# Rescheduling of the FFN input operands, early gate evacuation and weight sums around the first gate/up pairs

A Trainium2 kernel in Tile, reviewed for correctness before it was run.

## The reference

~~~python
import math
import jax, jax.numpy as jnp
from jax import lax
import numpy as np
D_MODEL = 1024
BATCH = 1
SEQ = 1024
DEPTH = 1
HEAD_DIM = 64
BLOCK = 128
A_Q_HEADS = 16
A_KV_HEADS = 2
A_GROUP = A_Q_HEADS // A_KV_HEADS
A_WINDOW = 128
B_PATTERNS = ((128, 1), (512, 4), (2048, 16))
B_HEADS_PER_GROUP = 8
B_HEADS = B_HEADS_PER_GROUP * len(B_PATTERNS)
A_Q_W = A_Q_HEADS * HEAD_DIM
A_KV_W = A_KV_HEADS * HEAD_DIM
B_W = B_HEADS * HEAD_DIM
B_OUT_W = B_HEADS_PER_GROUP * HEAD_DIM
IN_W = A_Q_W + 2 * A_KV_W + 3 * B_W + 2 * D_MODEL
D_FF = -(-8 * D_MODEL // (3 * 256)) * 256
ROPE_THETA = 10000.0
LN_EPS = 1e-5
DEEPNORM_ALPHA = (2 * DEPTH) ** 0.25
DEEPNORM_BETA = (8 * DEPTH) ** -0.25
NEG_INF = -1e30
kernel_name = "hybrid_swa_sink_dilated_gated_deepnorm_adaln"
def layer_norm(x, g, b):
    xf = x.astype(jnp.float32)
    mu = jnp.mean(xf, axis=-1, keepdims=True)
    xc = xf - mu
    var = jnp.mean(xc * xc, axis=-1, keepdims=True)
    y = xc * lax.rsqrt(var + LN_EPS)
    return (y * g.astype(jnp.float32) + b.astype(jnp.float32)).astype(x.dtype)
def rope(x, positions):
    half = HEAD_DIM // 2
    inv = ROPE_THETA ** (-jnp.arange(half, dtype=jnp.float32) / half)
    ang = positions.astype(jnp.float32)[..., None] * inv
    cos = jnp.cos(ang)[:, :, None, :]
    sin = jnp.sin(ang)[:, :, None, :]
    xf = x.astype(jnp.float32)
    x1, x2 = xf[..., :half], xf[..., half:]
    out = jnp.concatenate([x1 * cos - x2 * sin, x2 * cos + x1 * sin], axis=-1)
    return out.astype(x.dtype)
def banded_window_attention(q, k, v, n_back, sink=None):
    N, T, Hkv, G, dh = q.shape
    nblk = -(-T // BLOCK)
    pad = nblk * BLOCK - T
    qp = jnp.pad(q, ((0, 0), (0, pad), (0, 0), (0, 0), (0, 0)))
    kp = jnp.pad(k, ((0, 0), (BLOCK, pad), (0, 0), (0, 0)))
    vp = jnp.pad(v, ((0, 0), (BLOCK, pad), (0, 0), (0, 0)))
    qb = qp.reshape(N, nblk, BLOCK, Hkv, G, dh)
    kb = kp.reshape(N, nblk + 1, BLOCK, Hkv, dh)
    vb = vp.reshape(N, nblk + 1, BLOCK, Hkv, dh)
    kw = jnp.concatenate([kb[:, :-1], kb[:, 1:]], axis=2)
    vw = jnp.concatenate([vb[:, :-1], vb[:, 1:]], axis=2)
    s = jnp.einsum('nbqhgd,nbkhd->nbhgqk', qb, kw,
                   preferred_element_type=jnp.float32) * (dh ** -0.5)
    qi = jnp.arange(BLOCK)[:, None]
    ki = jnp.arange(2 * BLOCK)[None, :]
    dist = qi + BLOCK - ki
    kpos = jnp.arange(nblk)[:, None, None] * BLOCK + ki[None] - BLOCK
    mask = (dist >= 0) & (dist <= n_back) & (kpos >= 0)
    s = jnp.where(mask[None, :, None, None], s, NEG_INF)
    m = jnp.max(s, axis=-1)
    if sink is not None:
        sk = sink.astype(jnp.float32).reshape(Hkv, G)[None, None, :, :, None]
        m = jnp.maximum(m, sk)
    p = jnp.exp(s - m[..., None])
    denom = jnp.sum(p, axis=-1)
    if sink is not None:
        denom = denom + jnp.exp(sk - m)
    o = jnp.einsum('nbhgqk,nbkhd->nbqhgd', p, vw.astype(jnp.float32))
    denom_t = jnp.moveaxis(denom, -1, 2)
    o = o / denom_t[..., None]
    lse = jnp.moveaxis(m, -1, 2) + jnp.log(denom_t)
    o = o.reshape(N, nblk * BLOCK, Hkv, G, dh)[:, :T]
    lse = lse.reshape(N, nblk * BLOCK, Hkv, G)[:, :T]
    return o.astype(q.dtype), lse
def dilated_attention(q, k, v, window, dilation):
    Bn, T, H, dh = q.shape
    r = dilation
    tsub = -(-T // r)
    pad = tsub * r - T
    def to_strided(t):
        t = jnp.pad(t, ((0, 0), (0, pad), (0, 0), (0, 0)))
        return t.reshape(Bn, tsub, r, H, dh).transpose(0, 2, 1, 3, 4).reshape(Bn * r, tsub, H, dh)
    o, lse = banded_window_attention(to_strided(q)[:, :, :, None], to_strided(k), to_strided(v),
                                     window // r)
    o = o[:, :, :, 0].reshape(Bn, r, tsub, H, dh).transpose(0, 2, 1, 3, 4).reshape(Bn, tsub * r, H, dh)[:, :T]
    lse = lse[:, :, :, 0].reshape(Bn, r, tsub, H).transpose(0, 2, 1, 3).reshape(Bn, tsub * r, H)[:, :T]
    return o, lse
def mixer(u, positions, w_in, sinks, w_branch_a, w_branch_b, w_o):
    Bn, T, _ = u.shape
    proj = jnp.einsum('btd,de->bte', u, w_in)
    sizes = [A_Q_W, A_KV_W, A_KV_W, B_W, B_W, B_W, D_MODEL]
    offs, acc = [], 0
    for s_ in sizes:
        acc += s_
        offs.append(acc)
    qa, ka, va, qb, kb, vb, ga, gb = jnp.split(proj, offs, axis=-1)
    qa = rope(qa.reshape(Bn, T, A_Q_HEADS, HEAD_DIM), positions).reshape(Bn, T, A_KV_HEADS, A_GROUP, HEAD_DIM)
    ka = rope(ka.reshape(Bn, T, A_KV_HEADS, HEAD_DIM), positions)
    va = va.reshape(Bn, T, A_KV_HEADS, HEAD_DIM)
    oa, _ = banded_window_attention(qa, ka, va, A_WINDOW - 1, sinks)
    ya = jnp.einsum('bte,ed->btd', oa.reshape(Bn, T, A_Q_W), w_branch_a)
    qb = rope(qb.reshape(Bn, T, B_HEADS, HEAD_DIM), positions)
    kb = rope(kb.reshape(Bn, T, B_HEADS, HEAD_DIM), positions)
    vb = vb.reshape(Bn, T, B_HEADS, HEAD_DIM)
    outs, lses = [], []
    for g, (window, dil) in enumerate(B_PATTERNS):
        sl = slice(g * B_HEADS_PER_GROUP, (g + 1) * B_HEADS_PER_GROUP)
        o_g, l_g = dilated_attention(qb[:, :, sl], kb[:, :, sl], vb[:, :, sl], window, dil)
        outs.append(o_g)
        lses.append(l_g)
    o_all = jnp.stack(outs).astype(jnp.float32)
    wts = jax.nn.softmax(jnp.stack(lses), axis=0)
    ob = jnp.sum(wts[..., None] * o_all, axis=0).astype(u.dtype)
    yb = jnp.einsum('bte,ed->btd', ob.reshape(Bn, T, B_OUT_W), w_branch_b)
    merged = jax.nn.sigmoid(ga) * ya + jax.nn.sigmoid(gb) * yb
    return jnp.einsum('btd,de->bte', merged, w_o)
def swiglu(u, w_gate_up, w_down):
    h = jnp.einsum('btd,df->btf', u, w_gate_up)
    hg, hu = jnp.split(h, 2, axis=-1)
    return jnp.einsum('btf,fd->btd', jax.nn.silu(hg) * hu, w_down)
def setup_inputs(seed: int = 0) -> dict:
    key = jax.random.key(seed)
    ks = jax.random.split(key, 20)
    f32 = jnp.float32
    nrm = lambda k, shape, scale: jax.random.normal(k, shape, f32) * scale
    x = jax.random.normal(ks[0], (BATCH, SEQ, D_MODEL), f32)
    c = jax.random.normal(ks[1], (BATCH, D_MODEL), f32)
    offset = jax.random.randint(ks[2], (BATCH, 1), 0, 1024, dtype=jnp.int32)
    positions = offset + jnp.arange(SEQ, dtype=jnp.int32)[None, :]
    return {
        "x": x,
        "c": c,
        "positions": positions,
        "w_ada": nrm(ks[3], (DEPTH, D_MODEL, 6 * D_MODEL), 0.1 * D_MODEL ** -0.5),
        "b_ada": nrm(ks[4], (DEPTH, 6 * D_MODEL), 0.01),
        "w_in": nrm(ks[5], (DEPTH, D_MODEL, IN_W), D_MODEL ** -0.5),
        "sinks": nrm(ks[6], (DEPTH, A_Q_HEADS), 1.0),
        "w_branch_a": nrm(ks[7], (DEPTH, A_Q_W, D_MODEL), A_Q_W ** -0.5),
        "w_branch_b": nrm(ks[8], (DEPTH, B_OUT_W, D_MODEL), B_OUT_W ** -0.5),
        "w_o": nrm(ks[9], (DEPTH, D_MODEL, D_MODEL), DEEPNORM_BETA * D_MODEL ** -0.5),
        "ln1_g": 1.0 + nrm(ks[10], (DEPTH, D_MODEL), 0.02),
        "ln1_b": nrm(ks[11], (DEPTH, D_MODEL), 0.02),
        "w_gate_up": nrm(ks[12], (DEPTH, D_MODEL, 2 * D_FF), D_MODEL ** -0.5),
        "w_down": nrm(ks[13], (DEPTH, D_FF, D_MODEL), DEEPNORM_BETA * D_FF ** -0.5),
        "ln2_g": 1.0 + nrm(ks[14], (DEPTH, D_MODEL), 0.02),
        "ln2_b": nrm(ks[15], (DEPTH, D_MODEL), 0.02),
    }
def reference(x, c, positions, w_ada, b_ada, w_in, sinks, w_branch_a, w_branch_b, w_o,
              ln1_g, ln1_b, w_gate_up, w_down, ln2_g, ln2_b):
    c_act = jax.nn.silu(c)
    for l in range(DEPTH):
        mod = (jnp.einsum('bd,de->be', c_act, w_ada[l]) + b_ada[l])[:, None, :]
        shift_m, scale_m, gate_m, shift_f, scale_f, gate_f = jnp.split(mod, 6, axis=-1)
        u = x * (1.0 + scale_m) + shift_m
        y = mixer(u, positions, w_in[l], sinks[l], w_branch_a[l], w_branch_b[l], w_o[l])
        x = layer_norm(DEEPNORM_ALPHA * x + (1.0 + gate_m) * y, ln1_g[l], ln1_b[l])
        u = x * (1.0 + scale_f) + shift_f
        y = swiglu(u, w_gate_up[l], w_down[l])
        x = layer_norm(DEEPNORM_ALPHA * x + (1.0 + gate_f) * y, ln2_g[l], ln2_b[l])
    return x
_drawn_inputs = setup_inputs
def setup_inputs(seed=0):
    import zlib
    import numpy as np
    out = dict(_drawn_inputs(seed))
    spreads = {}
    factors = {'b_ada': 7.675,
     'sinks': 8.0,
     'ln1_g': 2.804,
     'ln1_b': 2.72,
     'ln2_g': 2.873,
     'ln2_b': 2.865}
    for name, (base, spread) in spreads.items():
        noise = np.random.default_rng([zlib.crc32(name.encode()), seed]).standard_normal(out[name].shape)
        drawn = base * np.exp(spread * noise) if base else spread * noise
        out[name] = __import__('jax').numpy.asarray(drawn.astype(out[name].dtype))
    for name, factor in factors.items():
        out[name] = (out[name] * factor).astype(out[name].dtype)
    return out
~~~

## The kernel before

This version passed the check below.

Parts that the change does not touch are left out, as marked.

~~~python
import math
from contextlib import ExitStack
import numpy as np
import concourse.bass as bass
import concourse.tile as tile
from concourse import mybir
from concourse._compat import with_exitstack
F32 = mybir.dt.float32
F32R = mybir.dt.float32r
I32 = mybir.dt.int32
AF = mybir.ActivationFunctionType
OP = mybir.AluOpType
PSUM = bass.MemoryType.PSUM
DRAM = bass.MemoryType.DRAM
P = 128
T = 1024
D = 1024
KC = D // P
HD = 64
NB = T // P
TH = T // 2
A_PAIRS = 8
B_PAIRS = 4
B_DIL = (1, 4, 16)
D_FF = 2816
NF = D_FF // P
ALPHA = 2.0 ** 0.25
EPS = 1e-5
NEG = -1e30
QS = HD ** -0.5
TWO_PI = (6.28125, 0.0019350051879882812, 3.0199159819567866e-07)
PI_F = 3.1415925
ROUND = 12582912.0
SWAP16 = [(i + 16) % 32 for i in range(32)]
class Weights:
    def __init__(self, nc, pool, raw_bufs=3):
        self.nc, self.pool, self.ahead = nc, pool, raw_bufs
        self.jobs, self.raws, self.done, self.sent, self.used = [], {}, [], 0, 0
        self.limit, self.scaled = None, set()
    def add(self, src, kh, scale=None, dest=None):
        self.jobs.append((src, kh, scale, dest))
    def send(self):
        while self.sent < min(len(self.jobs) if self.limit is None else self.limit, len(self.done) + self.ahead):
            raw = self.pool.tile([P, 512], F32, name="w_raw", tag="w_raw", bufs=self.ahead)
            self.nc.sync.dma_start(raw, self.jobs[self.sent][0])
            self.raws[self.sent] = raw
            self.sent += 1
    def scale(self, i):
        scale = self.jobs[i][2]
        if scale is not None and i not in self.scaled:
            self.nc.gpsimd.tensor_tensor(self.raws[i], self.raws[i], scale(), op=OP.mult)
            self.scaled.add(i)
    def step(self):
        i = len(self.done)
        if i >= (len(self.jobs) if self.limit is None else self.limit):
            return
        self.send()
        self.scale(i)
        _, kh, _, dest = self.jobs[i]
        raw = self.raws.pop(i)
        if dest is None:
            hi, lo = [self.pool.tile([P, 512], F32R, name=s, tag=s, bufs=4) for s in ("w_hi", "w_lo")]
        else:
            hi, lo = dest()
        self.nc.scalar.activation(hi, raw, AF.Copy)
        self.nc.vector.tensor_tensor(lo, raw, hi, op=OP.subtract)
        self.done.append((hi, lo, kh))
        self.send()
    def prepare(self, pieces):
        while len(self.done) < min(self.used + pieces, len(self.jobs)):
            self.step()
    def take(self, pieces):
# ... lines 73 to 79 left out
def decoder_layer(ctx: ExitStack, tc: tile.TileContext, I, out, dbg=None):
    nc = tc.nc
    dbg = dbg or {}
    const = ctx.enter_context(tc.tile_pool(name="const", bufs=1))
    wpool = ctx.enter_context(tc.tile_pool(name="wpool", bufs=2))
    bigu = ctx.enter_context(tc.tile_pool(name="bigu", bufs=8))
    dram = ctx.enter_context(tc.tile_pool(name="dram", bufs=1, space=DRAM))
    ctx.enter_context(tc.manual_schedule())
    c_raw = const.tile([P, KC], F32, name="c_raw")
    nc.sync.dma_start(c_raw, I["c"])
    b_pp = const.tile([P, 48], F32, name="b_pp")
    ident = const.tile([P, P], F32, name="ident")
    ones = const.tile([P, P], F32, name="ones")
    nc.vector.memset(ones, 1.0)
    def split(hi, lo, src):
        nc.scalar.activation(hi, src, AF.Copy)
        nc.vector.tensor_tensor(lo, src, hi, op=OP.subtract)
    c_act = const.tile([P, KC], F32, name="c_act")
    nc.scalar.activation(c_act, c_raw, AF.Exp, scale=-1.0)
# ... lines 99 to 101 left out
    def wide(name, pool, halves=(0, 1)):
        ts = {(s, t, k): pool.tile([P, 4, TH], F32R, name=f"{name}{s}{t}{k}", tag="big")
# ... lines 104 to 112 left out
    EARLY = 3
# ... lines 114 to 129 left out
    for i in range(len(steps)):
        g = 8 if i == 0 else i + 1
        if g in gate_of and i != 7:
            order.append(("g", g))
        if i == 0:
            order.append(("b", bridge))
        order.append(("w", i))
    for kind, i in order:
        if kind == "b" or (kind == "g" and i not in (*made_early, bridge)):
            add_chunk(I["w_in"][gate_of[i]], 2, 4)
        elif kind == "w":
            b, dc = steps[i]
            add_chunk(branch_w[b][dc], 1, 4)
    late, wd_t, pools = {}, {}, {"bigu": bigu}
    def pair_dest(store, key, pool, name):
        def dest():
            if key not in store:
                store[key] = [pools[pool(key)].tile([P, 2, D], F32R, name=name, tag="big"), 0]
# ... lines 148 to 151 left out
    for eh in range(2):
        for kp in range(4):
            add_chunk(I["w_o"][eh, kp], 2, 1, lambda eh=eh: gates[2][:, eh * 512:(eh + 1) * 512],
                      pair_dest(late, kp, lambda kp: "low", "o_hl") if eh else None)
    ws.limit = len(ws.jobs)
    groups = [2, 3, 4, 3, 3, 3, 4]
    down_pool = lambda f: "low" if sum(f >= e for e in np.cumsum(groups)) % 2 else "bigu"
# ... lines 159 to 164 left out
    tab = ph1.enter_context(tc.tile_pool(name="tab", bufs=1, side="right"))
    ps_pj = ph1.enter_context(tc.tile_pool(name="ps_pj", bufs=2, space=PSUM))
    ps_s = ph1.enter_context(tc.tile_pool(name="ps_s", bufs=2, space=PSUM))
    ps_t = ph1.enter_context(tc.tile_pool(name="ps_t", bufs=2, space=PSUM))
    ps_o = ph1.enter_context(tc.tile_pool(name="ps_o", bufs=2, space=PSUM))
    cos_t = tab.tile([P, T], F32, name="cos_t")
    sin_t = tab.tile([P, T], F32, name="sin_t")
    mask = tab.tile([P, 3, P], F32, name="mask")
    mask_c = tab.tile([P, P], F32, name="mask_c")
    sinks = tab.tile([P, 16], F32, name="sinks")
    nsinks = tab.tile([P, 16], F32, name="nsinks")
    freq = tab.tile([P, 3], F32, name="freq")
    oa_d = dram.tile([A_PAIRS, P, T], F32, name="oa_d")
    ob_d = dram.tile([B_PAIRS, P, T], F32, name="ob_d")
    ga_d = dram.tile([KC, P, T], F32, name="ga_d")
    st_d = dram.tile([B_PAIRS, 3, 2, 2, T], F32, name="st_d")
    wt_d = dram.tile([B_PAIRS, 3, 2, T], F32, name="wt_d")
    wa_d = dram.tile([A_PAIRS, 2, T], F32, name="wa_d")
    h_d = dram.tile([NF, P, T], F32, name="h_d")
    early = {}
    early_src = [*range(EARLY), 46 + early_gate_dc]
    NE = len(early_src)
    with tc.tile_pool(name="pro", bufs=2) as pro:
        wa_t, xt_t, raw_t, early_w, mod_t, low_t = {}, {}, {}, {}, {}, {}
        def fetch(j):
            wa_t[j] = pro.tile([P, 2, D], F32, name="wa", bufs=4)
            xt_t[j] = pro.tile([P, T], F32, name="xt", bufs=4)
# ... lines 192 to 199 left out
        def fetch_early(e):
            raw_t[e] = pro.tile([P, T], F32, name="e_raw", bufs=NE)
# ... lines 202 to 209 left out
        diag = pro.tile([P, KC, P], F32, name="diag", bufs=1)
# ... lines 211 to 214 left out
        c_all = pro.tile([P, D], F32, name="c_all", bufs=1)
        pc = [ps_t.tile([P, TH], F32, name="pt") for _ in range(2)]
        def keep_warm(n):
            junk = ps_o.tile([P, TH], F32, name="po")
# ... lines 219 to 225 left out
        def ada_sum(j):
            raw = pro.tile([P, 2], F32, name="mod_raw", bufs=2)
            mod_t[j] = mod = pro.tile([P, 2], F32, name="mod", bufs=3)
# ... lines 229 to 233 left out
        def modulate(j):
            mod = mod_t.pop(j)
            ut = pro.tile([P, T], F32, name="ut", bufs=2)
            for t in range(2):
                if t == 0 or j in (0, KC - 1):
                    s = slice(t * TH, (t + 1) * TH if j in (0, KC - 1) else T)
                    nc.scalar.activation(ut[:, s], xt_t[j][:, s], AF.Identity, bias=mod[:, 0:1], scale=mod[:, 1:2])
                nc.scalar.activation(u(0, t, j), ut[:, t * TH:(t + 1) * TH], AF.Copy)
            low_t[j] = ut
        def low_parts(j):
            ut = low_t.pop(j)
            for t in range(2):
                nc.vector.tensor_tensor(u(1, t, j), ut[:, t * TH:(t + 1) * TH], u(0, t, j), op=OP.subtract)
        def first_macs(j):
            todo = [(e, k) for e in range(NE) if j >= early_from[e] for k in ([j] if j > early_from[e] else range(j + 1))]
            def mms(e, k, i, part):
                for t in range(2):
                    nc.tensor.matmul(early[e][t], early_w[e][k][i], u(part, t, k), start=(k == 0 and i == part == 0),
                                     stop=(k == KC - 1 and part == 1), skip_group_check=True)
            def high(e, k):
                mms(e, k, 0, 0)
# ... lines 255 to 266 left out
        def table_steps():
# ... lines 268 to 271 left out
            nc.vector.tensor_scalar(turn, ang, 1.0 / (2.0 * math.pi), ROUND, op0=OP.mult, op1=OP.add)
            nc.vector.tensor_scalar(turn, turn, ROUND, None, op0=OP.subtract)
            yield
            nc.vector.scalar_tensor_tensor(ang, turn, -TWO_PI[0], ang, op0=OP.mult, op1=OP.add)
# ... lines 276 to 285 left out
        def early_split(j):
            hi, lo = [pro.tile([P, T], F32R, name=s, bufs=NE) for s in ("e_hi", "e_lo")]
            nc.scalar.activation(hi, raw_t[j], AF.Copy)
            nc.vector.tensor_tensor(lo, raw_t[j], hi, op=OP.subtract)
            early_w[j] = [[x[:, k * P:(k + 1) * P] for x in (hi, lo)] for k in range(KC)]
            pool = (ps_pj, ps_s, ps_o, ps_t)[j]
            early[j] = [pool.tile([P, TH], F32, name=("pj", "s", "po", "pt")[j]) for _ in range(2)]
# ... lines 293 to 324 left out
    att = ph1.enter_context(tc.tile_pool(name="att", bufs=2, side="right", reuse_waits="tile"))
# ... lines 326 to 349 left out
    def project(e, evacuate):
# ... lines 351 to 356 left out
        ps = [ps_pj.tile([P, TH], F32, name="pj") for _ in range(2)]
# ... lines 358 to 366 left out
    def rotary(e, r, then):
        res = att.tile([P, T], F32, name="o", bufs=4) if e == 2 else att.tile([P, T], F32, name="r", bufs=1)
        def evacuate(t, ps):
            a = att.tile([P, TH], F32, name="ra", bufs=2)
            b = att.tile([P, TH], F32, name="rb", bufs=2)
            s = slice(t * TH, (t + 1) * TH)
            nc.vector.tensor_tensor(a, ps, cos_t[:, s], op=OP.mult)
            nc.vector.stream_shuffle(b, ps, SWAP16)
            eng = nc.vector if t and e < EARLY else nc.gpsimd
            eng.tensor_tensor(b, b, sin_t[:, s], op=OP.mult)
            eng.tensor_tensor(residue_half(res, r, t), by_residue(a, r), by_residue(b, r), op=OP.add)
# ... lines 378 to 380 left out
    LO, HI = slice(0, 64), slice(64, 128)
    def q_stacks(e, r, box):
        def stack(res, h):
            own, other = ((LO, HI), (HI, LO))[h]
            q = att.tile([P, T], F32R, name="qs", bufs=4)
            nc.scalar.activation(q[own], res[own], AF.Copy)
            nc.vector.tensor_tensor(q[other], res[own], q[own], op=OP.subtract)
            box.setdefault("q", []).append(q)
        def then(res):
# ... lines 390 to 392 left out
    def k_stacks(e, r, box):
        def stack(res, h):
            own, other = ((LO, HI), (HI, LO))[h]
            kh = att.tile([P, T], F32R, name="kh", bufs=4)
            kl = att.tile([P, T], F32R, name="kl", bufs=4)
            nc.scalar.activation(kh[own], res[own], AF.Copy)
            nc.sync.dma_start(kh[other].bitcast(F32), kh[own].bitcast(F32))
            nc.vector.tensor_tensor(kl[own], res[own], kh[own], op=OP.subtract)
            nc.sync.dma_start(kl[other].bitcast(F32), kl[own].bitcast(F32))
            box.setdefault("kh", []).append(kh)
# ... lines 403 to 407 left out
    def values(e, r, box):
        vt = att.tile([P, T], F32, name="vt", bufs=1)
        box["v"] = v = att.tile([P, NB, P], F32, name="v", bufs=2)
        def turn(h):
            pt = ps_t.tile([P, 4, P], F32, name="pt")
# ... lines 413 to 421 left out
    def scores(un, qr):
        box, prev, st = un["box"], un["prev"], un["st"]
        probs = att.tile([P, 2, 2, 2, P], F32, name="probs", bufs=2)
        un["probs", qr] = probs
        khs, kls = (box["kh"], box["kl"]) if "kv" not in un else ([kv_a["kh"][un["kv"]]] * 2, [kv_a["kl"][un["kv"]]] * 2)
        pss = [ps_s.tile([P, 2, 2, P], F32, name="s") for _ in range(2)]
        blocks = [(i, 2 * qr + i, 0 if prev(2 * qr + i) else 1) for i in range(2)]
        for i, b, lo in blocks:
            for h in range(2):
                for n, ks in enumerate((khs, kls)):
                    nc.tensor.matmul(pss[h][:, i, lo:], box["q"][h][:, b * P:(b + 1) * P],
                                     ks[h][:, (b - 1 + lo) * P:(b + 1) * P], start=i == 0 and n == 0,
                                     stop=i == 1 and n == 1, skip_group_check=True)
        for h in range(2):
            for i, b, lo in blocks:
# ... lines 437 to 454 left out
    def turn_probs(un, qr):
        probs, half = un.pop(("probs", qr)), qr // 2
        if qr % 2 == 0:
            un["pts", half] = att.tile([P, 2, 8, P], F32, name="ptsb", bufs=2)
# ... lines 459 to 461 left out
        for h in range(2):
            if not (h and together):
                pt = ps_t.tile([P, 4, P], F32, name="pt")
            o = n if h and together else 0
            for i, (b, kb) in enumerate(part):
                nc.tensor.transpose(pt[:, o + i, :], probs[:, h, b - 2 * qr, int(kb == b)], ident)
# ... lines 468 to 471 left out
    def weigh(un, half):
        slots = slots_of(un, 4 * half, 4 * half + 4)
        jobs, i = [], 0
        while i < len(slots):
            b, kb = slots[i]
            n = 2 if i + 1 < len(slots) and slots[i + 1][1] == kb else 1
            jobs.append((kb, i, n, (b - 4 * half) * P))
            i += n
        po = ps_o.tile([P, TH], F32, name="po")
        pts = un.pop(("pts", half))
        if half == 0:
            un["o"] = att.tile([P, T], F32, name="o", bufs=4)
        v = kv_a["v"] if "kv" in un else un["box"]["v"]
        for ji, (kb, i, n, c0) in enumerate(jobs):
            for h in range(2):
                c = un["kv"] if "kv" in un else h
                nc.tensor.matmul(po[(LO, HI)[h], c0:c0 + n * P], v[:, kb, c * 64:(c + 1) * 64], pts[:, h, i:i + n, :],
                                 start=(ji == 0), stop=(ji == len(jobs) - 1), skip_group_check=True)
        nc.scalar.activation(un["o"][:, half * TH:(half + 1) * TH], po, AF.Copy)
    def tok(ap, r):
# ... lines 492 to 494 left out
    def send_stats(un):
        p, g = un["b"]
        pt = ps_t.tile([P, 4, P], F32, name="pt")
        nc.tensor.transpose(pt[:32, 0, :], un["st"].rearrange("p a h b -> p (a h b)"), ident)
        sr = att.tile([32, P], F32, name="sr", bufs=2)
# ... lines 500 to 502 left out
    def keep_sums(un):
        p, st = un["a"], un["st"]
        es = att.tile([P, 2, NB], F32, name="es", bufs=2)
# ... lines 506 to 510 left out
    def send_sums(p):
        es = sums.pop(("es", p))
        pt = ps_t.tile([P, 4, P], F32, name="pt")
        nc.tensor.transpose(pt[:16, 0, :], es.rearrange("p h b -> p (h b)"), ident)
        sr = att.tile([32, P], F32, name="sr", bufs=2)
        nc.vector.tensor_copy(sr[:16], pt[:16, 0, :])
        side(p)[0].dma_start(wa_d[p].rearrange("h (b q) -> (h b) q", q=P), sr[:16])
    def fetch_bcast(key, src):
        wb = att.tile([P, T], F32, name="wb", bufs=1) if key != A_PAIRS - 1 else att.tile([P, T], F32, name="vt", bufs=1)
# ... lines 520 to 522 left out
    def side(p):
        return (nc.gpsimd, nc.gpsimd) if p == A_PAIRS - 1 else (nc.sync, nc.vector)
    def scale_a(p):
        o = outs.pop(p)
# ... lines 527 to 530 left out
    def combine_load(p):
        buf = att.tile([P, T], F32, name="cst", bufs=1)
# ... lines 533 to 539 left out
    def combine_shares(p):
# ... lines 541 to 545 left out
        for g, r in enumerate(B_DIL):
            nc.vector.tensor_tensor(tok(st[:, g, 0], r), nat(nmx, r), tok(st[:, g, 0], r), op=OP.subtract)
        nc.scalar.activation(st[:, :, 0], st[:, :, 0], AF.Exp)
    def combine_weights(p):
# ... lines 550 to 561 left out
    def combine_apply(p, g):
        og, o0, r = outs[p, g], outs[p, 0], B_DIL[g]
        nc.vector.tensor_tensor(og, og, sums.pop((p, g)), op=OP.mult)
        if g:
            eng = nc.gpsimd if p == B_PAIRS - 1 else nc.vector
            eng.tensor_tensor(nat(o0, r), nat(o0, r), tok(og, r), op=OP.add)
        if g == 2:
# ... lines 569 to 587 left out
    def stream():
        for n, un in enumerate(units):
# ... lines 590 to 600 left out
            if n == 0:
                g = att.tile([P, T], F32, name="wb", bufs=1)
                yield from project(46 + lead_gate_dc, lambda t, ps: act_sigmoid(g[:, t * TH:(t + 1) * TH], ps))
                nc.sync.dma_start(ga_d[lead_gate_dc], g)
        for dc in tail_gates:
            g = att.tile([P, T], F32, name="r", bufs=1)
# ... lines 607 to 619 left out
    def tasks(n, i):
        last = unit(n - 1)
        if "b" in last and i == 0:
            send_stats(last)
            if last["b"][1] == 2:
                combine_load(last["b"][0])
        parts = (combine_shares, combine_weights, lambda p: fetch_bcast((p, 0), wt_d[p, 0]))
        if "b" in last and last["b"][1] == 2 and i > (last["b"][0] == B_PAIRS - 1):
            parts[i - 1 - (last["b"][0] == B_PAIRS - 1)](last["b"][0])
        if "a" in last and i == 2:
            send_sums(last["a"])
        if "a" in last and i == 3:
            fetch_bcast(last["a"], wa_d[last["a"]])
        last = unit(n - 2)
        if last.get("b", (0, 0))[1] == 2:
# ... lines 635 to 637 left out
            if (p < B_PAIRS - 1) <= i < 3:
                fetch_bcast((p, i), wt_d[p, i])
        if "a" in last and i == 0:
            scale_a(last["a"])
    LEAD = 6
# ... lines 643 to 645 left out
    g_early = att.tile([P, T], F32, name="cst", bufs=1)
# ... lines 647 to 651 left out
    for s in range(len(subs) + 2):
# ... lines 653 to 656 left out
        if s < len(subs):
            un, qr = subs[s]
            if qr == 0:
                un["st"] = att.tile([P, 2, 2, NB], F32, name="st", bufs=3)
# ... lines 661 to 688 left out
    zp = ctx.enter_context(tc.tile_pool(name="zp", bufs=2, side="right", reuse_waits="tile"))
    misc = ctx.enter_context(tc.tile_pool(name="misc", bufs=1, side="right", reuse_waits="tile"))
    pools["low"] = low = ctx.enter_context(tc.tile_pool(name="low", bufs=6, reuse_waits="tile"))
    ph2b = ExitStack()
    mix = ph2b.enter_context(tc.tile_pool(name="mix", bufs=2, reuse_waits="tile"))
    ps2x = ExitStack()
    ps_2 = ps2x.enter_context(tc.tile_pool(name="ps_2", bufs=8, space=PSUM, reuse_waits="tile"))
    merged = [zp.tile([P, 4, T], F32, name="zt", tag="zt") for _ in range(2)]
# ... lines 697 to 700 left out
    def send_parts(upto):
        while o_sent[0] < min(upto, len(o_src)) and len(o_raws) < 2:
            raw = mix.tile([P, T], F32, name="o_raw", bufs=2)
# ... lines 704 to 706 left out
    def o_parts(b):
        parts = []
        for k in range(4):
            send_parts(4 * b + 4)
            hl = low.tile([P, 2, T], F32R, name="o_hl", tag="big")
# ... lines 712 to 714 left out
    shsc = misc.tile([P, 2, KC], F32, name="shsc")
    def ada_steps():
        for m in (2, 3, 4, 5):
            acc = mix.tile([P, T], F32, name="acc", bufs=1)
            raws = {}
            for k in range(KC + 1):
                if k < KC:
                    raws[k] = mix.tile([P, T], F32, name="a_raw", bufs=2)
                    nc.sync.dma_start(raws[k], I["w_ada"][k * P:(k + 1) * P, m * D:(m + 1) * D])
                if k == 1:
                    nc.vector.tensor_scalar(acc, raws[0], c_act[:, 0:1], None, op0=OP.mult)
                elif k > 1:
                    nc.vector.scalar_tensor_tensor(acc, raws[k - 1], c_act[:, k - 1:k], acc, op0=OP.mult, op1=OP.add)
                yield
            yield
            if m in (2, 5):
                gt = (mix if m == 2 else misc).tile([P, T], F32, name=f"gate{m}", bufs=1)
                nc.sync.dma_start(gt, I["b_ada"][:, m * D:(m + 1) * D].to_broadcast([P, D]))
                for t in range(2):
                    s = slice(t * TH, (t + 1) * TH)
                    ps = ps_2.tile([P, TH], F32, name="p2")
# ... lines 736 to 739 left out
            else:
                ps = ps_2.tile([P, TH], F32, name="p2")
# ... lines 742 to 748 left out
    def make_gate(i, *steps, kept=False):
        g = mix.tile([P, T], F32, name="gt", bufs=2)
        gts[i] = g
        if i in (*made_early, bridge) and not kept:
            nc.sync.dma_start(g, ga_d[i - 8])
            return
        ps = [ps_2.tile([P, TH], F32, name="p2") for _ in range(2)]
        for n, t in enumerate(gemm_u(ps, ws.take(2), *steps)):
            if n % 4 == 2 and not kept:
                next(ada, None)
            if t is not None:
# ... lines 760 to 762 left out
    def merge(b, dc, t, ps, g):
        m = mrg(dc, t)
        if b == 0:
            nc.scalar.activation(m, ps, AF.Copy)
        elif b == 1:
            nc.vector.tensor_tensor(m, m, ps, op=OP.add)
            nc.gpsimd.tensor_tensor(m, m, g[:, t * TH:(t + 1) * TH], op=OP.mult)
        else:
            tmp = mix.tile([P, TH], F32, name="gy", tag="half", bufs=4)
            nc.vector.tensor_tensor(tmp, ps, g[:, t * TH:(t + 1) * TH], op=OP.mult)
            nc.gpsimd.tensor_tensor(m, m, tmp, op=OP.add)
    mg = None
    send_parts(2)
# ... lines 776 to 781 left out
    for kind, i in order:
# ... lines 783 to 798 left out
        ps = [ps_2.tile([P, TH], F32, name="p2") for _ in range(2)]
# ... lines 800 to 815 left out
    def norm_params(n):
        gb = misc.tile([P, 2, D], F32, name="gb", tag="gb")
# ... lines 818 to 821 left out
    def half_stats(tb, eh):
        if eh == 0:
            bst[tb] = misc.tile([P, 2, 6], F32, name="bst", bufs=3)
        nc.vector.bn_stats(bst[tb][:, eh], zrow(tb)[:, eh * 512:(eh + 1) * 512])
    def moments(tb):
        mv = misc.tile([P, 2], F32, name="bmv", bufs=3)
        nc.vector.bn_aggr(mv, bst.pop(tb))
        rs = misc.tile([P, 2], F32, name="brs", bufs=3)
# ... lines 830 to 832 left out
    def norm_quick(tb, gb, dst=None):
        z = zrow(tb)
        mv, rs = moments(tb)
        nc.vector.scalar_tensor_tensor(z, z, mv[:, 0:1], gb[:, 0], op0=OP.subtract, op1=OP.mult)
        nc.vector.reciprocal(rs[:, 0:1], rs[:, 0:1])
        for c in ((slice(0, D),) if dst is None else (slice(0, 512), slice(512, D))):
# ... lines 839 to 841 left out
    def norm_shared(tb, gb, dst):
# ... lines 843 to 847 left out
        def finish():
            nc.vector.tensor_tensor(z, z, gb[:, 0], op=OP.mult)
            nc.gpsimd.tensor_tensor(z, z, gb[:, 1], op=OP.add)
            nc.sync.dma_start(dst[tb * P:(tb + 1) * P], z)
        return finish
    zt = [zp.tile([P, 4, T], F32, name="zt", tag="zt") for _ in range(2)]
# ... lines 854 to 859 left out
    def fetch_x(tb, eh, pool):
        xr_t[tb, eh] = pool.tile([P, 512], F32, name="xr", tag="half" if eh == 0 else "r", bufs=XB[eh])
# ... lines 862 to 865 left out
    banks = [ps_2.tile([P, TH], F32, name="p2") for _ in range(NB)]
    for tb in range(XB[0]):
        fetch_x(tb, 0, mix)
    for kp in range(4):
        w = ws.take(2)
        for k2 in range(2):
            k = 2 * kp + k2
            for tb in range(NB):
                mac(banks[tb], m_blk(k, tb), w(k2), k == 0, k == KC - 1)
                if tb == 1 or (tb == 5 and k >= 2):
                    ws.step()
    for tb in range(NB):
# ... lines 878 to 883 left out
    gx = ctx.enter_context(tc.tile_pool(name="gx", bufs=2, side="right", reuse_waits="tile"))
    x2_ctx = ExitStack()
    x2p = x2_ctx.enter_context(tc.tile_pool(name="x2p", bufs=1, side="right", reuse_waits="tile"))
    ps_f = ctx.enter_context(tc.tile_pool(name="ps_f", bufs=6, space=PSUM, reuse_waits="tile"))
    ps_x = ctx.enter_context(tc.tile_pool(name="ps_x", bufs=2, space=PSUM, reuse_waits="tile"))
    lnpp = misc.tile([P, 2, KC], F32, name="lnpp")
# ... lines 890 to 898 left out
    def gain(tb, gb1):
        nc.gpsimd.tensor_tensor(zrow(tb), zrow(tb), gb1[:, 0], op=OP.mult)
        nc.gpsimd.tensor_tensor(zrow(tb), zrow(tb), gb1[:, 1], op=OP.add)
    def turned(dst, t, dc):
        px = ps_x.tile([P, 4, P], F32, name="px")
# ... lines 904 to 907 left out
    B = {}
    def operand(name, pool):
        B[name] = [pool.tile([P, 4, TH], F32R, name=f"{name}{s}", tag="big") for s in ("h", "l")]
    def split_to(name, k, src, eng=None):
        hi, lo = B[name]
        nc.scalar.activation(hi[:, k], src, AF.Copy)
        (eng or nc.vector).tensor_tensor(lo[:, k], src, hi[:, k], op=OP.subtract)
    raw11 = low.tile([P, 4, TH], F32, name="raw11", tag="big")
    raw21 = x2p.tile([P, 4, TH], F32, name="raw21")
    def early_input(dc):
# ... lines 918 to 920 left out
        turned(raw[:, k], 0, dc)
        split_to(name, k, raw[:, k], nc.gpsimd)
    raws, sums_w, ready = {}, {}, []
    def g_load(p, both=True):
        r1 = gx.tile([P, T], F32, name="r1", bufs=2)
        nc.sync.dma_start(r1, I["w_gate_up"][p])
        r2 = None
        if both:
            r2 = gx.tile([P, T], F32, name="r2", bufs=2)
            nc.sync.dma_start(r2, I["w_gate_up"][NF + p])
        raws[p] = (r1, r2)
    H0, H1 = slice(0, 512), slice(512, 1024)
    def g_sums(p, step):
        r1, r2 = raws[p]
        tt = nc.gpsimd.tensor_tensor
        if step == 0:
            s1 = gx.tile([P, 512], F32, name="s1", bufs=1)
            s2 = gx.tile([P, 512], F32, name="s2", bufs=1)
            sums_w[p] = (s1, s2)
            tt(s1, r2[:, H0], r2[:, H1], op=OP.add)
        elif step == 1:
            tt(sums_w[p][1], sums_w[p][0], r1[:, H0], op=OP.subtract)
        elif step == 2:
            tt(r2[:, H0], r1[:, H0], r2[:, H0], op=OP.subtract)
        else:
            tt(r1[:, H1], r1[:, H1], sums_w[p][1], op=OP.subtract)
    PRODUCTS = ("b11", "b21", "t2", "t1", "t3", "b22", "t4")
    def g_source(p, i):
        r1, r2 = raws[p]
        return (lambda: r1[:, H0], lambda: r1[:, H1], lambda: sums_w[p][1], lambda: sums_w[p][0],
                lambda: r2[:, H0], lambda: r1[:, H1], lambda: r2[:, H1])[i]()
    def g_split(p, i):
        hi, lo = [wpool.tile([P, 512], F32R, name=s, tag=s, bufs=4) for s in ("w_hi", "w_lo")]
        split(hi, lo, g_source(p, i))
        ready.append((hi, lo))
    def product(ps, i, first):
        hi, lo = ready.pop(0)
        b = B[PRODUCTS[i]]
        for k in range(4):
            c = slice(k * P, (k + 1) * P)
            for n, (w, m) in enumerate(((hi, b[0]), (hi, b[1]), (lo, b[0]))):
                nc.tensor.matmul(ps, w[:, c], m[:, k], start=first and k == 0 and n == 0, stop=k == 3 and n == 2,
                                 skip_group_check=True)
    EARLY_PAIRS = 3
    INPUT_AT = {5: (2, 4, 6), 6: (1, 3, 5), 7: (2, 5)}
    input_dc = iter(range(KC))
    fetch_x(0, 1, x2p)
    fetch_x(1, 1, x2p)
    for tb in range(NB):
        half_stats(tb, 0)
        ps = ps_f.tile([P, TH], F32, name="pf")
        for k in range(KC):
            mac(ps, m_blk(k, tb), w_late[k // 2](k % 2), k == 0, k == KC - 1)
            if k in INPUT_AT.get(tb, ()):
                early_input(next(input_dc))
        residual(ps, tb, 1)
        if tb + 2 < NB:
            fetch_x(tb + 2, 1, x2p)
        half_stats(tb, 1)
        normalize(tb)
        if tb == 3:
            g_load(0, False)
            g_load(1, False)
        if tb in (4, 5):
            g_split(tb - 4, 0)
            g_split(tb - 4, 1)
        if tb == 5:
            g_load(2, False)
            g_load(0)
        if tb == 6:
            for step in range(3):
                g_sums(0, step)
    acc = {}
    for p in range(EARLY_PAIRS):
        acc[p] = [ps_f.tile([P, TH], F32, name="pf") for _ in range(2)]
    for name, pool in (("t2", bigu), ("t1", bigu), ("t3", low), ("b22", low)):
        operand(name, pool)
    raw_t2 = low.tile([P, 4, TH], F32, name="raw_t2", tag="big")
    spare = misc.tile([P, 4, TH], F32, name="spare", tag="gb")
    late, gated = {}, {}
    def late_input(k):
        r12, r22 = [spare[:, 2 + i] if k == 3 else x2p.tile([P, TH], F32, name="r", tag="r", bufs=6) for i in range(2)]
        turned(r12, 1, k)
        turned(r22, 1, k + 4)
        late[k] = r12, r22
        nc.vector.tensor_tensor(raw11[:, k], r12, raw11[:, k], op=OP.subtract)
        nc.vector.tensor_tensor(raw_t2[:, k], r22, raw11[:, k], op=OP.subtract)
        split_to("t2", k, raw_t2[:, k])
    def late_rest(name, k):
        r12, r22 = late[k]
        if name == "t1":
            split_to("t1", k, raw11[:, k])
            nc.gpsimd.tensor_tensor(r12, r22, r12, op=OP.subtract)
        elif name == "t3":
            split_to("t3", k, r12)
        elif name == "b22":
            split_to("b22", k, r22)
        else:
            split_to("t4", k, raw21[:, k])
    def early_gate(p):
        gated[p] = wpool.tile([P, TH], F32, name="w_raw", tag="w_raw", bufs=3) if p == 0 else spare[:, p - 1]
        nc.scalar.activation(gated[p], acc[p][0], AF.Copy)
        nc.vector.tensor_tensor(gated[p], gated[p], acc[p][1], op=OP.add)
    product(acc[0][0], 0, True)
    g_split(2, 0)
    product(acc[0][1], 1, True)
    g_split(2, 1)
    g_load(1)
    for k, (p, i) in enumerate(((1, 0), (1, 1), (2, 0), (2, 1))):
        late_input(k)
        if k:
            late_rest("t1", k - 1)
        product(acc[p][i], i, True)
        if k == 1:
            g_split(0, 2)
        if k in (0, 2):
            early_gate(k // 2)
    late_rest("t1", 3)
    g_split(0, 3)
    jobs = [(p, i) for p in range(NF) for i in range(2 if p < EARLY_PAIRS else 0, 7)]
    prepared = [2]
    def g_prepare(upto):
        while prepared[0] < min(upto, len(jobs)):
            p, i = jobs[prepared[0]]
            if i == 5:
                g_sums(p, 3)
            g_split(p, i)
            prepared[0] += 1
    hs, h_raw = {}, {}
    def h_load(f):
        h_raw[f] = gx.tile([P, T], F32, name="h_raw", tag="r1" if f % 2 else "r2", bufs=2)
        nc.sync.dma_start(h_raw[f], h_d[f])
    def h_prepare(f):
        hs[f] = pools[down_pool(f)].tile([P, 2, T], F32R, name="h", tag="big")
        split(hs[f][:, 0], hs[f][:, 1], h_raw.pop(f))
    n = 0
    for p in range(NF):
        ps = dict(zip("ab", acc.pop(p))) if p in acc else {}
        if p == 1:
            x2_ctx.close()
            ev = ctx.enter_context(tc.tile_pool(name="ev", bufs=1, side="right", reuse_waits="tile"))
        s, g = {}, [None, None]
        def kept(name):
            if p:
                return ev.tile([P, TH], F32, name=name, bufs=4 if name == "g" else 1)
            return x2p.tile([P, TH], F32, name="r", tag="r", bufs=6)
        for i in range(7):
            if p == 0 and i == 2:
                late_rest("t3", 0)
                early_gate(2)
            elif (p, i) in jobs:
                g_prepare(n + 3)
            bank = "abacaca"[i]
            if bank not in ps:
                ps[bank] = ps_f.tile([P, TH], F32, name="pf")
            if (p, i) in jobs:
                product(ps[bank], i, i in (0, 1, 3))
                n += 1
            x = ps[bank]
            if i in (0, 2):
                g[i // 2] = gated.get(p) if i == 0 else None
                if not g[i // 2]:
                    g[i // 2] = kept("g")
                    nc.scalar.activation(g[i // 2], x, AF.Copy)
            if p == 0 and i == 2:
                for k in range(1, 4):
                    late_rest("t3", k)
                operand("t4", low)
                g_prepare(n + 2)
            if i in (3, 4):
                s[i] = kept(f"c{i}")
                nc.scalar.activation(s[i], x, AF.Copy)
            if i in (1, 5):
                t = i // 5
                if t or p not in gated:
                    nc.vector.tensor_tensor(g[t], g[t], x, op=OP.add)
                nc.scalar.activation(g[t], g[t], AF.Silu)
            if i == 4:
                nc.gpsimd.tensor_tensor(s[4], s[4], s[3], op=OP.add)
            if i == 6:
                nc.vector.tensor_tensor(g[0], g[0], x, op=OP.mult)
                nc.vector.tensor_tensor(g[1], g[1], s[4], op=OP.mult)
                for t in range(2):
                    nc.sync.dma_start(h_d[p][:, t * TH:(t + 1) * TH], g[t])
            if p == 0 and i in (3, 4):
                for k in range(4):
                    if i == 3:
                        nc.vector.tensor_tensor(raw21[:, k], raw21[:, k], raw_t2[:, k], op=OP.subtract)
                    late_rest({3: "b22", 4: "t4"}[i], k)
            if p + 1 < NF:
                if i == 4 and p + 2 < NF:
                    g_load(p + 2)
                if i in (2, 3, 4):
                    g_sums(p + 1, i - 2)
                if p == NF - 2 and i == 5:
                    ws.limit = None
                    ws.send()
            else:
                if i == 0:
                    h_load(0)
                    h_load(1)
                    for j in range(3):
                        ws.scale(len(ws.done) + j)
                if i in (2, 4):
                    h_prepare(i // 2 - 1)
                    h_load(i // 2 + 1)
                for _ in range({2: 2, 3: 1, 5: 1}.get(i, 0)):
                    ws.step()
            if p == EARLY_PAIRS and i == 0:
                gb1 = norm_params(1)
            if i == 6 and EARLY_PAIRS <= p < EARLY_PAIRS + NB:
                gain(p - EARLY_PAIRS, gb1)
    gb2 = norm_params(2)
    f0, ends, nxt = 0, [], 3
    for gi, n in enumerate(groups):
        fs = range(f0, f0 + n)
        f0 += n
        last = gi == len(groups) - 1
        todo = [] if last else list(range(f0, f0 + groups[gi + 1]))
        prepare_at = {0: (), 3: (1, 3, 5), 4: (1, 2, 4, 6)}[len(todo)]
        for f in todo[:2]:
            if f not in h_raw:
                h_load(f)
        for tb in range(NB):
            c = slice(tb * P, (tb + 1) * P)
            if tb in prepare_at:
                f = todo.pop(0)
                h_prepare(f)
                ws.step()
                ws.step()
                if len(todo) > 1:
                    h_load(todo[1])
            for eh in range(2):
                es = slice(eh * 512, (eh + 1) * 512)
                pd = ps_f.tile([P, TH], F32, name="pf")
# ... lines 1156 to 1160 left out
                if last:
                    half_stats(tb, eh)
                    if eh == 0 and tb:
                        ends.pop(0)()
            if last:
# ... lines 1166 to 1221 left out
def kernel(**inputs):
# ... lines 1223 to 1227 left out
    for name, a in arrays.items():
        a = np.ascontiguousarray(a)
        feed[f"in_{name}"] = a
        aps[name] = nc.dram_tensor(f"in_{name}", a.shape, mybir.dt.from_np(a.dtype), kind="ExternalInput").ap()
    out = nc.dram_tensor("out", (T, D), F32, kind="ExternalOutput").ap()
# ... lines 1233 to 1237 left out
~~~

## The change

The change spreads the work that prepares the seven Winograd operands more evenly around the start of the gate/up GEMM. The transposed first-half inputs start one token block earlier. The t2, t1 and t3 splits are staggered through the four early products, and b22 and t4 each move one product earlier. Gate evacuation for pairs 1 and 2 and the first Silu move to later points where ScalarE and VectorE have room, so TensorE should wait less.

~~~diff
--- before.py
+++ after.py
@@ -961,9 +961,9 @@
             for n, (w, m) in enumerate(((hi, b[0]), (hi, b[1]), (lo, b[0]))):
                 nc.tensor.matmul(ps, w[:, c], m[:, k], start=first and k == 0 and n == 0, stop=k == 3 and n == 2,
                                  skip_group_check=True)
     EARLY_PAIRS = 3
-    INPUT_AT = {5: (2, 4, 6), 6: (1, 3, 5), 7: (2, 5)}
+    INPUT_AT = {4: (7,), 5: (4, 6), 6: (3, 5, 7), 7: (3, 5)}
     input_dc = iter(range(KC))
     fetch_x(0, 1, x2p)
     fetch_x(1, 1, x2p)
     for tb in range(NB):
@@ -986,9 +986,9 @@
             g_split(tb - 4, 1)
         if tb == 5:
             g_load(2, False)
             g_load(0)
-        if tb == 6:
+        if tb == 7:
             for step in range(3):
                 g_sums(0, step)
     acc = {}
     for p in range(EARLY_PAIRS):
@@ -1004,14 +1004,15 @@
         turned(r22, 1, k + 4)
         late[k] = r12, r22
         nc.vector.tensor_tensor(raw11[:, k], r12, raw11[:, k], op=OP.subtract)
         nc.vector.tensor_tensor(raw_t2[:, k], r22, raw11[:, k], op=OP.subtract)
-        split_to("t2", k, raw_t2[:, k])
     def late_rest(name, k):
         r12, r22 = late[k]
-        if name == "t1":
+        if name == "t2":
+            split_to("t2", k, raw_t2[:, k])
+            nc.gpsimd.tensor_tensor(r12, r22, r12, op=OP.subtract)
+        elif name == "t1":
             split_to("t1", k, raw11[:, k])
-            nc.gpsimd.tensor_tensor(r12, r22, r12, op=OP.subtract)
         elif name == "t3":
             split_to("t3", k, r12)
         elif name == "b22":
             split_to("b22", k, r22)
@@ -1027,17 +1028,22 @@
     g_split(2, 1)
     g_load(1)
     for k, (p, i) in enumerate(((1, 0), (1, 1), (2, 0), (2, 1))):
         late_input(k)
-        if k:
+        if k in (1, 2):
             late_rest("t1", k - 1)
+        late_rest("t2", k)
+        if k > 1:
+            late_rest("t3", k - 2)
         product(acc[p][i], i, True)
-        if k == 1:
-            g_split(0, 2)
-        if k in (0, 2):
-            early_gate(k // 2)
-    late_rest("t1", 3)
-    g_split(0, 3)
+        if k == 0:
+            early_gate(0)
+        else:
+            g_split(0, k + 1) if k < 3 else None
+    for k in (2, 3):
+        late_rest("t1", k)
+    for k in (2, 3):
+        late_rest("t3", k)
     jobs = [(p, i) for p in range(NF) for i in range(2 if p < EARLY_PAIRS else 0, 7)]
     prepared = [2]
     def g_prepare(upto):
         while prepared[0] < min(upto, len(jobs)):
@@ -1064,13 +1070,12 @@
             if p:
                 return ev.tile([P, TH], F32, name=name, bufs=4 if name == "g" else 1)
             return x2p.tile([P, TH], F32, name="r", tag="r", bufs=6)
         for i in range(7):
-            if p == 0 and i == 2:
-                late_rest("t3", 0)
-                early_gate(2)
-            elif (p, i) in jobs:
+            if (p, i) in jobs:
                 g_prepare(n + 3)
+            if (p, i) in ((0, 5), (1, 4)):
+                early_gate(p + 1)
             bank = "abacaca"[i]
             if bank not in ps:
                 ps[bank] = ps_f.tile([P, TH], F32, name="pf")
             if (p, i) in jobs:
@@ -1082,32 +1087,32 @@
                 if not g[i // 2]:
                     g[i // 2] = kept("g")
                     nc.scalar.activation(g[i // 2], x, AF.Copy)
             if p == 0 and i == 2:
-                for k in range(1, 4):
-                    late_rest("t3", k)
                 operand("t4", low)
-                g_prepare(n + 2)
             if i in (3, 4):
                 s[i] = kept(f"c{i}")
                 nc.scalar.activation(s[i], x, AF.Copy)
             if i in (1, 5):
                 t = i // 5
                 if t or p not in gated:
                     nc.vector.tensor_tensor(g[t], g[t], x, op=OP.add)
-                nc.scalar.activation(g[t], g[t], AF.Silu)
+                if t or p:
+                    nc.scalar.activation(g[t], g[t], AF.Silu)
             if i == 4:
                 nc.gpsimd.tensor_tensor(s[4], s[4], s[3], op=OP.add)
             if i == 6:
                 nc.vector.tensor_tensor(g[0], g[0], x, op=OP.mult)
                 nc.vector.tensor_tensor(g[1], g[1], s[4], op=OP.mult)
                 for t in range(2):
                     nc.sync.dma_start(h_d[p][:, t * TH:(t + 1) * TH], g[t])
-            if p == 0 and i in (3, 4):
+            if p == 0 and i in (2, 3):
                 for k in range(4):
-                    if i == 3:
+                    late_rest({2: "b22", 3: "t4"}[i], k)
+                    if i == 2:
                         nc.vector.tensor_tensor(raw21[:, k], raw21[:, k], raw_t2[:, k], op=OP.subtract)
-                    late_rest({3: "b22", 4: "t4"}[i], k)
+            if p == 0 and i == 4:
+                nc.scalar.activation(g[0], g[0], AF.Silu)
             if p + 1 < NF:
                 if i == 4 and p + 2 < NF:
                     g_load(p + 2)
                 if i in (2, 3, 4):
~~~

## The check

The check is the build for the chip, then a run in the instruction-level simulator with its race detector on. The run must end, and the outputs must be finite and agree with the reference within bounds. The ways it can end:

A. it passes
B. a data race: two accesses to the same memory (SBUF, PSUM or DRAM) that nothing orders, a PSUM bank conflict among them
C. a semaphore race: a wait that different increments can meet, or an increment or clear that is not ordered with a wait and can change what the wait sees
D. deadlock or hang: instructions wait on each other for ever, whether the build finds the cycle, the simulator stops, or the run times out
E. NaN or inf turns up in an output or on the way
F. wrong values: finite, but they differ from the reference by more than the check allows
G. a read of memory that was never written or still holds another tile's data, or an access out of bounds
H. the build refuses the kernel: no space, an operand or instruction that the hardware rules do not allow, or a check of the builder such as low-precision accumulation
I. the chip stops the program with an error

## The review, before the run

The schedule is manual, so each engine runs in code order and Tile adds the waits. The questions are whether any value is read before the code writes it, and whether any slot is needed before its holder's last access.

**Operand arithmetic.** `late_input(k)` forms t1 in `raw11` and t2 in `raw_t2`, both from the original `r12`. The in-place `nc.gpsimd.tensor_tensor(r12, r22, r12, ...)` now sits in `late_rest("t2", k)`, after both. Every t3 split follows it:
- t2 runs at k = 0, 1, 2, 3.
- t1 covers blocks 0 and 1 at k = 1 and 2, then 2 and 3 after the loop.
- t3 covers blocks 0 and 1 at k = 2 and 3, then 2 and 3 after the loop.

All four blocks of each are written before products (0,2), (0,3) and (0,4). b22 is split at i=2 and read at i=5. t4 is split at i=3 and read at i=6. `raw21 -= raw_t2` runs at i=2, before the t4 split. The formulas are unchanged.

**Early inputs.** `INPUT_AT` holds 1+2+3+2 = 8 entries, which matches `iter(range(KC))`. The first now falls at tb=4, k=7. It transposes rows of blocks 0..3, and `normalize(3)` is already issued. Nothing it reads should depend on block 4. The body of `early_input` is partly hidden, so this is the least visible point.

**`low`, six slots.** `raw11`, `raw_t2`, two t3 and two b22 tiles make six. The t4 pair needs two back. `raw11` ends at `late_rest("t1", 3)` and `raw_t2` ends at the i=2 subtraction. Both come before t4's first write at i=3. The w_o tiles in this pool end with the tb loop, before t3's first write.

**`x2p` tag "r", six slots.** `r12` and `r22` for k=0..2 fill all six, and k=3 uses `spare`. `kept("g")` at p=0, i=2 needs one. All t3 splits are already done, so three `r12` tiles are free. c3 and c4 also fit. Nothing touches `x2p` after `x2_ctx.close()` at p=1.

**PSUM, `ps_f` with six banks.** This place deserves the least trust. The three `acc` pairs hold all six, and pair 0 needs bank "c" at i=3. Before the change, three "b" banks had been evacuated by then. Now only `acc[0][1]` has been, by `early_gate(0)` at k=0. One is enough: p=0 skips its own i=1 read because 0 is in `gated`, and it asks for no other bank. Strict rotation would hand it `acc[0][0]`, which is still accumulating. The old version would have hung on that too, so slots come from a free pool.

**Later gates.** `early_gate(1)` at (0,5) and `early_gate(2)` at (1,4) run before `acc.pop(1)` and `acc.pop(2)`. They also precede products (1,2) and (2,2), which add onto bank "a". They therefore read exactly products 0 and 1. `gated.get(p)` finds each at i=0. `spare[:, 0]` and `spare[:, 1]` are disjoint from the k=3 inputs in `spare[:, 2:]`. The tile's last use is at p=2, before `norm_params(1)` takes tag "gb" at p=3.

**Silu.** For p=0 it moves to i=4, once, and `g[0]` is multiplied at i=6. `if t or p` keeps the others, including t=1 of pair 0.

**Weight queue.** `ready` is consumed as (0,0), (0,1), (1,0), (1,1), (2,0), (2,1), (0,2), (0,3), the order of the splits. The conditional `g_split(0, k + 1)` gives (0,2) at k=1 and (0,3) at k=2, so `prepared = [2]` holds. With `w_hi` and `w_lo` at four slots, (0,2) and (0,3) reuse those of (1,0) and (1,1), and (0,4) reuses (2,0). All those products are already issued.

**Sums.** `g_sums(0, …)` at tb=7 still precedes g_split(0,2) at k=1. `s1` and `s2` have one buffer each. Pair 1 rewrites `s1` at the end of p=0, i=2, after g_split(0,3). It rewrites `s2` at the end of i=3, after `g_sums(0, 3)`. `g_load(2)` at i=4 follows all of pair 0's splits.

No tile grows, no new operand form appears, and no dtype changes.

A 91%, B 1%, C 0.5%, D 3.5%, E 0.5%, F 1.5%, G 1%, H 0.7%, I 0.3%.

Forecast: A.

## The result

The version passed the check.

## An earlier try

An earlier version of this change deadlocked:

~~~text
DeadlockException: Deadlock detected!
Tile t4l_10456 (needed by I-10490, InstTensorTensor from kernel.py::914) is waiting for a slot of tag 'big' of pool 'low' (bufs=6); all of that tag's slots are held by b22h_10248, b22l_10249, raw_t2_10250, t3h_10246, t3l_10247, t4h_10455.
Tile r2_10523 (needed by I-10524, InstDMACopy from kernel.py::930) is waiting for a slot of tag 'r2' (without tag= or offset=, a tile's tag is its name) of pool 'gx' (bufs=2); all of that tag's slots are held by r2_10113, r2_10286.
If the tiles on a line above must be live at the same time, raise bufs= for their tag or give some of them another tag.
  line 1238, in kernel: with tile.TileContext(nc) as tc:
~~~

From that version to this one:

~~~diff
--- before.py
+++ after.py
@@ -1101,21 +1101,21 @@
             if i == 4:
                 nc.gpsimd.tensor_tensor(s[4], s[4], s[3], op=OP.add)
             if i == 6:
                 nc.vector.tensor_tensor(g[0], g[0], x, op=OP.mult)
                 nc.vector.tensor_tensor(g[1], g[1], s[4], op=OP.mult)
                 for t in range(2):
                     nc.sync.dma_start(h_d[p][:, t * TH:(t + 1) * TH], g[t])
             if p == 0 and i in (2, 3):
                 for k in range(4):
-                    if i == 3:
+                    late_rest({2: "b22", 3: "t4"}[i], k)
+                    if i == 2:
                         nc.vector.tensor_tensor(raw21[:, k], raw21[:, k], raw_t2[:, k], op=OP.subtract)
-                    late_rest({2: "b22", 3: "t4"}[i], k)
             if p == 0 and i == 4:
                 nc.scalar.activation(g[0], g[0], AF.Silu)
             if p + 1 < NF:
                 if i == 4 and p + 2 < NF:
                     g_load(p + 2)
                 if i in (2, 3, 4):
                     g_sums(p + 1, i - 2)
                 if p == NF - 2 and i == 5:
                     ws.limit = None
~~~

## Which parts matter

Each of these was run through the same check:

- the change without its part at lines 965 to 965 (from `INPUT_AT = {5: (2, 4, 6), 6: (1, 3, 5), 7: (2, 5)}`) of the kernel before: passed the check
- the change without its part at lines 990 to 990 (from `if tb == 6:`) of the kernel before: passed the check
- the change without its part at lines 1008 to 1039 (from `split_to("t2", k, raw_t2[:, k])`) of the kernel before: was refused by the build ("  line 1232, in kernel: with tile.TileContext(nc) as tc:")

## Why

The change holds because each moved piece of work still comes after what it reads, and each buffer's last access still comes before the next holder's first write.

**`low`, tag "big", six slots: the tightest place.**
- Before the t4 pair, the six slots go to `raw11`, `raw_t2`, two t3 tiles and two b22 tiles. The t4 pair needs two of them back.
- `raw11` is last read by `late_rest("t1", 3)`, in the loop `for k in (2, 3)`.
- `raw_t2` is last read by `nc.vector.tensor_tensor(raw21[:, k], raw21[:, k], raw_t2[:, k], op=OP.subtract)`. The passing version runs all four of these at `i == 2`. The first t4 split runs at `i == 3`.

**The earlier try decides this point.**
- It kept that subtraction at `i == 3`, inside the same `for k in range(4)` loop as the t4 split.
- In code order, trip k=0 subtracts block 0 and then splits t4 block 0, which is the first write of both t4 tiles. The subtractions of blocks 1 to 3 come later.
- `t4h_10455` obtained a slot. The six holders printed are b22 twice, t3 twice, `raw_t2_10250` and `t4h_10455`, and `raw11` is gone.
- `t4l_10456` then waited for the slot of `raw_t2_10250`, since the products of every later pair still read t3, b22 and t4. Its remaining readers are VectorE subtractions of trips 1 to 3, and VectorE already stood at the t4l subtraction of trip 0. Neither could move.
- The second line of the message follows from the first. Counting `g_load` calls that make an `r2`, pairs 0 and 1 hold the two slots, and the third request is `g_load(2)` at `(0, 4)`. Pair 0's `r2` is last read by `g_split(0, 6)`, prepared at `i == 4`, and its VectorE half is queued behind the stuck instruction.

**In-place `r12`.** t1 and t2 are formed from the original `r12` in `late_input`. The GpSimd rewrite now sits in `late_rest("t2", k)`, and every t3 split follows t2 of its block, as in `if k > 1: late_rest("t3", k - 2)`. A t3 split placed before t2 of the same block would read the old `r12` and give wrong values (not run).

**The parts depend on each other.** The run without lines 1008 to 1039 was refused by the build. That part holds every remaining t3 split, because the later part deletes the old ones at `i == 2`. Without it, product `(0, 4)` reads an operand that nothing writes. Only the `tile.TileContext` line of the message is printed, so this is the likely reason and not a shown one.

**PSUM, `ps_f`.** The three `acc` pairs fill six banks. Bank "c" at `(0, 3)` takes the one freed by `early_gate(0)` at k=0, since `acc[0][1]` is not read again. `early_gate(1)` at `(0, 5)` and `early_gate(2)` at `(1, 4)` precede products `(1, 2)` and `(2, 2)`, which add onto the same "a" banks. A copy of those "a" banks taken after those products would hold a larger sum (not run).

**Weights.** The splits enter `ready` as (0,2) at k=1 and (0,3) at k=2, which is what `prepared = [2]` expects. Each reuses a `w_hi`/`w_lo` slot whose product is already issued.

**Early inputs and sums.** The runs without the `INPUT_AT` part and without the `tb == 7` part both passed. Taken one at a time, neither move is needed for the rest to pass the check.

The evidence does not settle whether the change saves time. The slip cases marked above were not run.

## On a chip

The pass says nothing about the time the rescheduling saves, and no run on a chip is shown. The Trainium skill's page "ScalarE: Activation LUTs" says functions are evaluated from fitted tables with per-function error budgets; whether the moved `Silu` and the final error stay within bounds on a chip rests on nothing shown.

## The review in hindsight

The forecast was right, and the step that separates this version from the earlier try is the one on `low`: "`raw_t2` ends at the i=2 subtraction. Both come before t4's first write at i=3." That compares the last read over all four trips with the first write of the new tile. The earlier try failed on exactly this comparison.

The ranking did not match where the earlier try failed. The review called the `ps_f` banks the place that "deserves the least trust", and gave `low` no such mark. The six slots of `low` had no spare: the t4 pair needed both freed slots, and one of them depended on a VectorE loop finishing before another VectorE write. The code shows this without a run, because the last four reads of `raw_t2` are in a loop and t4 takes its slots on trip 0.

The `ps_f` argument itself was sound. Strict rotation would also have stopped the kernel before the change, which passed. The remark that `g_load(2)` "follows all of pair 0's splits" is correct too, and it explains the second line of the deadlock message.

## What to carry to other kernels

When a new tile takes the slot of an old one, compare the old tile's last access over every trip of its loop with the new tile's first write on trip 0. If both run on one engine in code order and share a loop, and no other slot comes free, the first write can block the reads that would free its slot, so finish all the reads in an earlier loop. When work is moved between code regions, check that each operand still has a write ahead of its reads in the version as a whole: here one part deletes the old t3 splits and another supplies the new ones, and the version without the latter was refused, though the printed message does not give the reason.
